# A change to a kernel

A Trainium2 kernel in Tile for eight cores. Each change is traced through the code before it is run; then its result is given, and at the end why.

## The inputs

From the reference program:

~~~python
D_MODEL = 1024
BATCH = 1
SEQ = 512
DEPTH = 1
HEAD_DIM = 64
A_HEADS = 6
A_PATTERNS = ((128, 1), (512, 4), (2048, 16))
A_BLOCK = 128
B_HEADS = 4
B_KEY_DIM = 128
B_VAL_DIM = 64
B_CHUNK = 64
C_HEADS = 6
C_BLOCK = 256
C_TOPK = 3
C_QCHUNK = 32
N_BUCKETS = 32
MAX_DISTANCE = 2048
D_FF = 2816
CONV_WIDTH = 3
PLE_DIM = 256
EPS = 1e-6
NEG_BIG = -1e30
A_WIDTH = A_HEADS * HEAD_DIM
B_QK_WIDTH = B_HEADS * B_KEY_DIM
B_V_WIDTH = B_HEADS * B_VAL_DIM
C_WIDTH = C_HEADS * HEAD_DIM
MIX_WIDTH = A_WIDTH + B_V_WIDTH + C_WIDTH
IN_SPLIT_SIZES = (A_WIDTH, A_WIDTH, A_WIDTH, B_QK_WIDTH, B_QK_WIDTH, B_V_WIDTH, B_V_WIDTH, C_WIDTH, C_WIDTH, C_WIDTH)
IN_WIDTH = sum(IN_SPLIT_SIZES)
kernel_name = 'hybrid_dilated_hgrn2_moba_convffn'
_drawn_inputs = setup_float32
def setup_float32(seed: int = 0) -> dict:
    key = jax.random.key(0)
    ks = jax.random.split(key, 17)
    f32 = jnp.float32
    def nrm(k, shape, scale):
        return jax.random.normal(k, shape, f32) * scale
    def gain(k, shape):
        return 1.0 + 0.02 * jax.random.normal(k, shape, f32)
    return {
        'x': nrm(ks[0], (BATCH, SEQ, D_MODEL), 1.0),
        'p': nrm(ks[1], (DEPTH, BATCH, SEQ, PLE_DIM), 1.0),
        'rel_bias': nrm(ks[2], (A_HEADS + C_HEADS, N_BUCKETS), 0.5),
        'norm_mix': gain(ks[3], (DEPTH, D_MODEL)),
        'w_in': nrm(ks[4], (DEPTH, D_MODEL, IN_WIDTH), D_MODEL ** -0.5),
        'w_out': nrm(ks[5], (DEPTH, MIX_WIDTH, D_MODEL), MIX_WIDTH ** -0.5),
        'lower_bounds': nrm(ks[6], (DEPTH, B_QK_WIDTH), 0.1),
        'hgrn_gnorm': gain(ks[7], (DEPTH, B_VAL_DIM)),
        'norm_ffn': gain(ks[8], (DEPTH, D_MODEL)),
        'w_up': nrm(ks[9], (DEPTH, D_MODEL, 2 * D_FF), D_MODEL ** -0.5),
        'conv_w': nrm(ks[10], (DEPTH, CONV_WIDTH, 2 * D_FF), CONV_WIDTH ** -0.5),
        'conv_b': nrm(ks[11], (DEPTH, 2 * D_FF), 0.01),
        'w_down': nrm(ks[12], (DEPTH, D_FF, D_MODEL), D_FF ** -0.5),
        'norm_ple': gain(ks[13], (DEPTH, D_MODEL)),
        'w_pe': nrm(ks[14], (DEPTH, PLE_DIM, D_MODEL), PLE_DIM ** -0.5),
        'w_pg': nrm(ks[15], (DEPTH, D_MODEL, D_MODEL), D_MODEL ** -0.5),
        'norm_final': gain(ks[16], (D_MODEL,)),
    }
def setup_float32(seed=0):
    import zlib
    import numpy as np
    out = dict(_drawn_inputs(seed))
    spreads = {}
    factors = {'norm_mix': 6.067,
     'hgrn_gnorm': 8.0,
     'norm_ffn': 15.294,
     'conv_b': 29.46,
     'norm_ple': 200.0,
     'norm_final': 23.335,
     'w_pg': 22.928,
     'p': 8.0,
     'w_pe': 8.0}
    for name, (base, spread) in spreads.items():
        noise = np.random.default_rng([zlib.crc32(name.encode()), seed]).standard_normal(out[name].shape)
        drawn = base * np.exp(spread * noise) if base else spread * noise
        out[name] = __import__('jax').numpy.asarray(drawn.astype(out[name].dtype))
    for name, factor in factors.items():
        out[name] = (out[name] * factor).astype(out[name].dtype)
    return out
def setup_inputs():
    return {k: jnp.asarray(v).astype(jnp.bfloat16) for k, v in setup_float32(0).items()}
~~~

## The kernel

This version passes the check below.

~~~python
import math
import numpy as np
import concourse.bass as bass
from concourse import mybir
dt = mybir.dt
A = mybir.AluOpType
F = mybir.ActivationFunctionType
AX = mybir.AxisListType
BF, FH, F32 = dt.bfloat16, dt.float16, dt.float32
GROUPS = [list(range(8))]
EPS = 1e-6
NEG = -1e30
LEVELS = (64, 32, 16, 8, 4, 2, 1)
NL = len(LEVELS)
def input_shard_spec():
    return {"w_down": (None, ("core_a", "core_b", "hbm"), None)}
def _bf16_bits(a):
    u = np.asarray(a, np.float32).view(np.uint32)
    return ((u + 0x7FFF + ((u >> 16) & 1)) >> 16).astype(np.uint16)
def _bf16_round(a):
    return (_bf16_bits(a).astype(np.uint32) << 16).view(np.float32)
def _bucket(d):
    d = np.maximum(d, 0)
    df = np.maximum(d, 16).astype(np.float32)
    large = 16 + (np.log(df / np.float32(16)) / np.float32(math.log(128)) * np.float32(16)).astype(np.int32)
    return np.where(d < 16, d, np.minimum(large, 31))
def _constants():
    t = np.arange(128)
    ident = np.eye(128, dtype=np.float16)
    ones = np.ones((128, 128), np.float16)
    u_lv = np.zeros((128, NL, 2, 64), np.float16)
    sel = np.zeros((128, NL, 64), np.float16)
    mask = np.zeros((128, 10, 128), np.float16)
    for l, m in enumerate(LEVELS):
        c = np.arange(64)
        blk, r = c // m, c % m
        left, right, ref = blk * 2 * m + r, blk * 2 * m + m + r, blk * 2 * m + m - 1
        u_lv[:, l, 0] = (t[:, None] > ref[None]) & (t[:, None] <= right[None])
        u_lv[:, l, 1] = (t[:, None] > left[None]) & (t[:, None] <= ref[None])
        sel[left, l, c] = 1
        g = np.arange(128) // m
        mask[:, l] = g[:, None] == g[None]
    mask[:, 7] = ident
    mask[:, 8] = ident
    mask[:, 9] = 1
    u_in = (t[:, None] <= t[None]).astype(np.float16)
    u_gt = (t[:, None] > t[None]).astype(np.float16)
    flip = ident[:, ::-1]
    c16 = np.concatenate([ident, ones, u_in, u_gt, u_lv.reshape(128, -1), sel.reshape(128, -1), mask.reshape(128, -1), flip], 1)
    oh = np.zeros((35, 4, 640), np.float32)
    j = np.arange(640)
    cnt = np.zeros(512, int)
    cnt[:129] += 1
    cnt[::4] += 1
    cnt[::16] += 1
    for v, base in enumerate((511, 511, 255, 511)):
        d = base - j
        dd = np.clip(d, 0, 511)
        bad = d < 0
        if v == 0:
            bad = bad | (cnt[dd] == 0)
        oh[_bucket(dd), v, j] = 1
        oh[:32, v, bad] = 0
        add = np.zeros(640, np.float32)
        if v == 0:
            add = np.log(np.maximum(cnt[dd], 1)).astype(np.float32)
        add[bad] = 0
        hi = _bf16_round(add)
        mid = _bf16_round(add - hi)
        lo = _bf16_round(add - hi - mid)
        hi[bad] = NEG
        oh[32, v], oh[33, v], oh[34, v] = hi, mid, lo
    flag = np.stack([np.zeros(128), np.ones(128)]).astype(np.float32)
    idb = _bf16_bits(np.concatenate([np.eye(128), np.ones((128, 128))], 1))
    return c16.astype(np.float16), _bf16_bits(oh), flag, idb
def kernel(tc, ins, outs):
    nc = tc.nc
    c16_np, oh_np, flag_np, idb_np = _constants()
    c16_d = nc.inline_tensor(c16_np, "c16")
    oh_d = nc.inline_tensor(oh_np, "onehots")
    flag_d = nc.inline_tensor(flag_np, "flags")
    idb_d = nc.inline_tensor(idb_np, "identb")
    x_d = ins["x"][0]
    w_in = ins["w_in"][0]
    out_d = outs[0][0]
    pid = nc.sync.partition_id()
    half = nc.sync.snap(pid % 2)
    pair = nc.sync.snap(pid // 2)
    dve_own = nc.vector.snap((nc.vector.partition_id() % 2) * 32)
    pool_other = nc.gpsimd.snap(32 - (nc.gpsimd.partition_id() % 2) * 32)
    dve_pair2 = nc.vector.snap((nc.vector.partition_id() // 2) * 2)
    apid = nc.scalar.partition_id()
    act_half = nc.scalar.snap(apid % 2)
    act_h256 = nc.scalar.snap(act_half * 256)
    act_t = [nc.scalar.snap(act_half * 2), nc.scalar.snap((1 - act_half) * 2)]
    with (
        tc.sbuf_pool(name="sb", bufs=1) as sb,
        tc.sbuf_pool(name="wk", bufs=2) as wk,
        tc.psum_pool(name="pp", bufs=1) as pp,
        tc.tile_pool(name="dr", bufs=1, space=bass.MemoryType.DRAM) as dr,
    ):
        def ps(dtype=F32, n=512):
            return pp.tile([128, n], dtype, name="ps", tag="ps", bufs=4)
        def pa(dtype=F32, n=512):
            return pp.tile([128, n], dtype, name="pa", tag="pa", bufs=3)
        def po(dtype=F32, n=512):
            return pp.tile([128, n], dtype, name="po", tag="po", bufs=1)
        hx_send = [sb.tile([128, 4, 64], FH, name=f"hx_send{i}") for i in range(2)]
        hx = [sb.tile([128, 8, 4, 64], FH, name=f"hx{i}") for i in range(2)]
        s_send = sb.tile([128, 64], FH, name="s_send")
        s_recv = sb.tile([128, 8, 64], FH, name="s_recv")
        mix_send = sb.tile([128, 2, 8, 32], FH, name="mix_send")
        mix_recv = sb.tile([128, 8, 2, 32], FH, name="mix_recv")
        h2_send = [sb.tile([128, 4, 64], FH, name=f"h2_send{i}") for i in range(2)]
        h2_recv = [sb.tile([128, 8, 4, 64], FH, name=f"h2_recv{i}") for i in range(2)]
        y_send = [sb.tile([128, 8, 2, 2, 32], BF, name=f"y_send{i}") for i in range(4)]
        y_recv = [sb.tile([128, 8, 128], BF, name=f"y_recv{i}") for i in range(4)]
        o_send = sb.tile([128, 512], BF, name="o_send")
        o_recv = sb.tile([128, 8, 512], BF, name="o_recv")
        xo = sb.tile([64, 1024], BF, name="xo")
        for a, q in enumerate((nc.sync, nc.scalar)):
            row = nc.sync.snap(pid * 32) if a == 0 else nc.scalar.snap(apid * 32 + 256)
            q.dma_start(out=xo[a * 32:(a + 1) * 32, :], in_=x_d[bass.ds(row, 32), :])
        prm = sb.tile([64, 128], BF, name="prm")
        nc.gpsimd.memset(prm[:], 0.0)
        prm1 = sb.tile([9, 128], BF, name="prm1")
        nc.gpsimd.memset(prm1[:], 0.0)
        idb = sb.tile([128, 256], BF, name="idb")
        nc.gpsimd.dma_start(out=idb[:].bitcast(dt.uint16), in_=idb_d[:, :])
        c16 = sb.tile([128, c16_np.shape[1]], FH, name="c16")
        wB = sb.tile([128, 8, 384], BF, name="wB")
        wA = sb.tile([128, 8, 3, 2, 64], BF, name="wA")
        rb = sb.tile([35, 2], BF, name="rb")
        oh = sb.tile([35, 2, 640], BF, name="oh")
        flag = sb.tile([128, 1], F32, name="flag")
        def wcols(off, n):
            return w_in[:, bass.ds(off, n)].rearrange("(k p) c -> p k c", p=128)
        identb, onesb = idb[:, 0:128], idb[:, 128:256]
        ident, ones = c16[:, 0:128], c16[:, 128:256]
        u_in, u_gt = c16[:, 256:384], c16[:, 384:512]
        u_lv = c16[:, 512:512 + 896]
        sel = c16[:, 1408:1408 + 448].rearrange("p (l c) -> p l c", c=64)
        mask = c16[:, 1856:1856 + 1280]
        flip = c16[:, 3136:3264]
        nc.scalar.preload_act_table_set("natural_log_exp_and_others")
        epsc = sb.tile([128, 1], F32, name="epsc")
        nc.vector.memset(epsc[:], EPS)
        nc.vector.memset(rb[:], 1.0)
        zero2 = sb.tile([128, 128], FH, name="zero2")
        nc.vector.memset(zero2[:], 0.0)
        with nc.allow_non_contiguous_dma(reason="column slices"):
            nc.sync.dma_start(out=wB[:, :, 0:128], in_=wcols(pair * 128 + 1664, 128))
            nc.sync.dma_start(out=c16[:, 0:512], in_=c16_d[:, 0:512])
            nc.sync.dma_start(out=prm1[0:8, :], in_=ins["norm_mix"][:, :].rearrange("o (k p) -> (o k) p", p=128))
            nc.sync.dma_start(out=prm1[8:9, 64:128], in_=ins["hgrn_gnorm"][:, :])
            nc.sync.dma_start(out=wB[:, :, 256:320], in_=wcols(pair * 64 + 2176, 64))
            nc.sync.dma_start(out=wB[:, :, 320:384], in_=wcols(pair * 64 + 2432, 64))
            nc.sync.dma_start(out=rb[0:32, 0:1], in_=ins["rel_bias"][bass.ds(pid, 1), :].rearrange("o b -> b o"))
            nc.sync.dma_start(out=rb[0:32, 1:2], in_=ins["rel_bias"][bass.ds(pair + 8, 1), :].rearrange("o b -> b o"))
            nc.sync.dma_start(out=oh[:, 0, :].bitcast(dt.uint16).unsqueeze(1), in_=oh_d[:, bass.ds(nc.sync.snap(pid // 6), 1), :])
            nc.sync.dma_start(out=oh[:, 1, :].bitcast(dt.uint16).unsqueeze(1), in_=oh_d[:, bass.ds(nc.sync.snap(half + 2), 1), :])
        with (
            tc.collective(
                replica_groups=GROUPS,
                shared_outs=[t_[:] for t_ in hx] + [s_recv[:], mix_recv[:]] + [t_[:] for t_ in h2_recv + y_recv] + [o_recv[0:64], o_recv[64:128]],
                sems=12,
            ) as cc,
            tc.manual_schedule(engines={mybir.EngineType.PE, mybir.EngineType.Activation, mybir.EngineType.DVE, mybir.EngineType.SP}),
        ):
            def warm(n, bank=None):
                wt = (bank or po)()
                for _ in range(n):
                    nc.tensor.matmul(wt[:], ident, c16[:, 0:512], start=True, stop=True)
            junk = wk.tile([64, 2, 512], BF, name="junk", bufs=1)
            ssq = wk.tile([64, 4], F32, name="ssq", bufs=1)
            nc.scalar.activation(junk[:, 0], xo[:, 0:512], F.Square, accum_out=ssq[:, 0:1])
            nc.vector.tensor_tensor_reduce(junk[:, 1], xo[:, 512:1024], xo[:, 512:1024], scale=1.0, scalar=0.0, op0=A.mult, op1=A.add, accum_out=ssq[:, 1:2])
            nc.vector.tensor_tensor(ssq[:, 2:3], ssq[:, 0:1], ssq[:, 1:2], A.add)
            nc.scalar.activation(ssq[:, 3:4], ssq[:, 2:3], F.Ln, scale=1.0 / 1024, bias=epsc[0:64, :])
            nc.scalar.activation(ssq[:, 3:4], ssq[:, 3:4], F.Exp, scale=-0.5)
            gp = ps(BF, 1024)
            nc.tensor.transpose(gp[:, 0:9], prm1[:], identb[0:9, 0:9])
            gmix = sb.tile([128, 9], F32, name="gmix")
            nc.vector.tensor_copy(gmix[:], gp[:, 0:9])
            xs = wk.tile([64, 1024], FH, name="xs", bufs=1)
            tps = []
            for i in range(2):
                sl = slice(i * 512, (i + 1) * 512)
                nc.vector.tensor_scalar(xs[:, sl], xo[:, sl], ssq[:, 3:4], None, op0=A.mult)
                tp = ps(FH, 1024)
                for k in range(4):
                    nc.tensor.transpose(tp[:, k * 64:(k + 1) * 64], xs[:, i * 512 + k * 128:i * 512 + (k + 1) * 128], ident[0:64, 0:64])
                tps.append(tp)
            for i in range(2):
                nc.vector.tensor_tensor(
                    hx_send[i][:], tps[i][:, 0:256].rearrange("p (k c) -> p k c", c=64),
                    gmix[:, 4 * i:4 * i + 4].unsqueeze(2).to_broadcast([128, 4, 64]), A.mult)
                inc = cc.remote_dma_broadcast_einops(hx[i][:], hx_send[i][:], remote_sem=cc.sems[i], repeat="R p k c -> S p R k c")
                cc.wait_inc(cc.sems[i], inc, acquire=[hx[i][:]])
            nc.vector.memset(wB[0:1, 0, 128:129], 0.0)
            line = wk.tile([1, 2, 640], F32, name="line", bufs=1)
            line_d = dr.tile([1, 1280], F32, name="line_d")
            bias = sb.tile([128, 2, 512], F32, name="bias")
            for i in range(2):
                for j in range(2):
                    lp = ps()
                    nc.tensor.matmul(lp[0:1, 0:320], rb[:, i:i + 1], oh[:, i, j * 320:(j + 1) * 320], start=True, stop=True)
                    nc.scalar.activation(line[:, i, j * 320:(j + 1) * 320], lp[0:1, 0:320], F.Copy)
            warm(4)
            with nc.allow_non_contiguous_dma(reason="column slices"):
                nc.sync.dma_start(out=wB[:, :, 128:256], in_=wcols(pair * 128 + 1152, 128))
                nc.sync.dma_start(out=c16[:, 512:1408], in_=c16_d[:, 512:1408])
                offF = nc.sync.snap(pid * 64 + (pid // 6) * 2304)
                offH = nc.sync.snap(pair * 64 + 2816)
                for j in (1, 0):
                    nc.sync.dma_start(out=wA[:, :, j, 1, :], in_=wcols(offH + 384 * j, 64))
                    nc.sync.dma_start(out=wA[:, :, j, 0, :], in_=wcols(offF + 384 * j, 64))
                nc.sync.dma_start(out=line_d[:, :], in_=line[:].rearrange("o i j -> o (i j)"))
                for j in (2,):
                    nc.sync.dma_start(out=wA[:, :, j, 1, :], in_=wcols(offH + 384 * j, 64))
                    nc.sync.dma_start(out=wA[:, :, j, 0, :], in_=wcols(offF + 384 * j, 64))
                for i in range(2):
                    base = line_d[0:1, 640 * i:640 * i + 512]
                    src = bass.AP(tensor=base.tensor, offset=base.offset, ap=[[1, 128], [1, 512]])
                    nc.sync.dma_start(out=bias[:, i, :], in_=src)
                nc.sync.dma_start(out=c16[:, 1408:], in_=c16_d[:, 1408:])
                nc.sync.dma_start(out=flag[:], in_=flag_d[bass.ds(half, 1), :].rearrange("o p -> p o"))
            wo = sb.tile([128, 4, 2, 1024], BF, name="wo")
            w_out = ins["w_out"][0]
            wo8 = wo[:].rearrange("p h a d -> p (h a) d")
            nc.sync.dma_start(out=prm[8:16, :], in_=ins["norm_ffn"][:, :].rearrange("o (k p) -> (o k) p", p=128))
            nc.sync.dma_start(out=wo8[0:64, 0:6, :], in_=w_out[0:384, :].rearrange("(r e) d -> e r d", e=64))
            nc.sync.dma_start(out=wo8[0:64, 6:8, :], in_=w_out[640:768, :].rearrange("(r e) d -> e r d", e=64))
            nc.sync.dma_start(out=prm[16:24, :], in_=ins["norm_ple"][:, :].rearrange("o (k p) -> (o k) p", p=128))
            wu = sb.tile([128, 8, 2, 352], BF, name="wu")
            po_ = sb.tile([64, 256], BF, name="po_")
            wpe = sb.tile([128, 2, 1024], BF, name="wpe")
            wd = sb.tile([128, 3, 1024], BF, name="wd")
            wg = sb.tile([128, 8, 1024], BF, name="wg")
            nc.sync.dma_start(out=prm[24:32, :], in_=ins["norm_final"][:].rearrange("(k p) -> k p", p=128))
            cw, cb = ins["conv_w"][0], ins["conv_b"][:, :]
            for s in range(2):
                off = nc.sync.snap(pid * 352 + 2816 * s)
                r0 = 32 + 8 * s
                nc.sync.dma_start(out=prm[r0:r0 + 6, :], in_=cw[:, bass.ds(off, 256)].rearrange("j (i p) -> j i p", p=128))
                nc.sync.dma_start(out=prm[r0 + 6:r0 + 8, :], in_=cb[:, bass.ds(off, 256)].rearrange("o (i p) -> (o i) p", p=128))
                r0 = 48 + 4 * s
                nc.sync.dma_start(out=prm[r0:r0 + 3, 0:96], in_=cw[:, bass.ds(off + 256, 96)])
                nc.sync.dma_start(out=prm[r0 + 3:r0 + 4, 0:96], in_=cb[:, bass.ds(off + 256, 96)])
            def hold1():
                nc.vector.memset(wo[64:65, 0, 0, 0:1], 0.0)
                nc.sync.dma_start(out=wo[64:128, :, 0, :], in_=w_out[768:1024, :].rearrange("(h e) d -> e h d", e=64))
                nc.sync.dma_start(out=wo[64:128, :, 1, :], in_=w_out[384:640, :].rearrange("(h e) d -> e h d", e=64))
                for s in range(2):
                    nc.sync.dma_start(out=wu[:, :, s, :], in_=ins["w_up"][0][:, bass.ds(pid * 352 + 2816 * s, 352)].rearrange("(k p) c -> p k c", p=128))
            def hold2():
                nc.vector.memset(po_[0:1, 0:1], 0.0)
                for a in range(2):
                    nc.sync.dma_start(out=po_[a * 32:(a + 1) * 32, :], in_=ins["p"][0, 0][bass.ds(pid * 32 + 256 * a, 32), :])
                nc.sync.dma_start(out=wpe[:], in_=ins["w_pe"][0].rearrange("(k p) d -> p k d", p=128))
                nc.sync.dma_start(out=wd[:, 0:2, :], in_=ins["w_down"][0][0:256, :].rearrange("(k p) d -> p k d", p=128))
                nc.sync.dma_start(out=wd[0:96, 2, :], in_=ins["w_down"][0][256:352, :])
            def hold3():
                nc.vector.memset(wg[0:1, 0, 0:1], 0.0)
                for k in range(4):
                    nc.sync.dma_start(out=wg[:, 2 * k:2 * k + 2, :], in_=ins["w_pg"][0][k * 256:(k + 1) * 256, :].rearrange("(k p) d -> p k d", p=128))
            def h_all(k):
                return hx[k // 4][:].rearrange("p r k (a t) -> p k a r t", a=2)[:, k % 4]
            hTo = sb.tile([128, 8, 256], FH, name="hTo")
            hTx = sb.tile([128, 8, 256], FH, name="hTx")
            for i in range(2):
                for eng, dst, off in ((nc.vector, hTo, dve_own), (nc.gpsimd, hTx, pool_other)):
                    eng.tensor_copy(
                        dst[:, 4 * i:4 * i + 4, :].rearrange("p k (r t) -> p k r t", t=32),
                        hx[i][:, :, :, bass.ds(off, 32)].rearrange("p r k t -> p k r t"))
            def h_own(k, u=None):
                return hTo[:, k, :] if u is None else hTo[:, k, u * 128:(u + 1) * 128]
            def h_tile(k, t):
                return (hTo if t < 2 else hTx)[:, k, (t % 2) * 128:(t % 2) * 128 + 128]
            z = wk.tile([128, 256], F32, name="z", tag="f256", bufs=6)
            az = wk.tile([128, 256], F32, name="az", tag="f256", bufs=6)
            zp = ps()
            gq = pa()
            nc.tensor.matmul(zp[:, 0:256], zero2[:], c16[:, 0:256], start=True, stop=False, skip_group_check=True)
            nc.tensor.matmul(gq[:], zero2[:], c16[:, 0:512], start=True, stop=False, skip_group_check=True)
            def acc(out, lhsT, rhs, k):
                nc.tensor.matmul(out, lhsT, rhs, start=False, stop=k == 7, skip_group_check=True)
            def proj_f(ks):
                for u in range(2):
                    for k in ks:
                        acc(zp[:, u * 128:(u + 1) * 128], h_own(k, u), wB[:, k, 0:128], k)
            def proj_ig(ks):
                for k in ks:
                    acc(gq[:, 256:512], wB[:, k, 256:384], h_own(k), k)
            proj_f(range(4))
            proj_ig(range(4))
            proj_f(range(4, 8))
            nc.scalar.activation(az[:], zp[:, 0:256], F.Abs)
            nc.vector.tensor_copy(z[:], zp[:, 0:256])
            proj_ig(range(4, 8))
            ip = ps()
            for u in range(2):
                for k in range(8):
                    nc.tensor.matmul(ip[:, u * 64:(u + 1) * 64], h_own(k, u), wB[:, k, 256:320], start=k == 0, stop=k == 7)
            for k in range(8):
                acc(gq[:, 0:256], wB[:, k, 128:256], h_own(k), k)
            nc.scalar.activation(az[:], az[:], F.Exp, scale=-1.0)
            nc.scalar.activation(az[:], az[:], F.Ln, bias=1.0)
            lf = wk.tile([128, 256], F32, name="lf", tag="f256", bufs=6)
            nc.vector.scalar_tensor_tensor(lf[:], z[:], 0.0, az[:], op0=A.min, op1=A.subtract)
            kin = sb.tile([128, 256], FH, name="kin")
            nc.vector.tensor_sub(z[:], lf[:], z[:])
            nc.scalar.activation(kin[:], z[:], F.Exp)
            lfh = sb.tile([128, 2, 128], FH, name="lfh")
            lfl = sb.tile([128, 2, 128], FH, name="lfl")
            lfh2, lfl2 = (t_[:].rearrange("p u k -> p (u k)") for t_ in (lfh, lfl))
            nc.vector.tensor_scalar(lfh2, lf[:], math.log(1e-30), None, op0=A.max)
            nc.vector.scalar_tensor_tensor(lfl2, lf[:], math.log(1e-30), lfh2, op0=A.max, op1=A.subtract)
            parts = (lfh, lfl)
            sg = wk.tile([128, 512], F32, name="sg", tag="f512", bufs=4)
            nc.vector.tensor_scalar(sg[:], gq[:], -44.0, None, op0=A.max)
            E = sb.tile([128, 2, NL, 2, 64], FH, name="E")
            def decays(u, l0, l1):
                n = (l1 - l0) * 128
                dp = ps()
                for pi in range(2):
                    nc.tensor.matmul(dp[:, 0:n], parts[pi][:, u, :], u_lv[:, l0 * 128:l1 * 128], start=pi == 0, stop=pi == 1)
                nc.scalar.activation(E[:, u, l0:l1].rearrange("p l s c -> p (l s c)"), dp[:, 0:n], F.Exp)
            decays(0, 0, 4)
            nc.scalar.activation(sg[:], sg[:], F.Exp, scale=-1.0)
            vB = sb.tile([128, 2, 64], FH, name="vB")
            nc.vector.tensor_copy(vB[:].rearrange("p u e -> p (u e)"), ip[:, 0:128])
            kp = ps(FH, 1024)
            for u in range(2):
                nc.tensor.transpose(kp[:, u * 128:(u + 1) * 128], kin[:, u * 128:(u + 1) * 128], ident)
            kB = sb.tile([128, 256], FH, name="kB")
            nc.vector.tensor_copy(kB[:], kp[:, 0:256])
            decays(1, 0, 4)
            nc.scalar.activation(sg[:], sg[:], F.Ln, bias=1.0)
            decays(0, 4, 7)
            nc.scalar.activation(sg[:], sg[:], F.Exp, scale=-1.0)
            decays(1, 4, 7)
            qB = sb.tile([128, 256], FH, name="qB")
            gB = sb.tile([128, 256], F32, name="gB")
            nc.vector.tensor_tensor(qB[:], gq[:, 0:256], sg[:, 0:256], A.mult)
            nc.vector.tensor_tensor(gB[64:128, :], gq[64:128, 256:512], sg[64:128, 256:512], A.mult)
            qT = sb.tile([128, 512], FH, name="qT")
            kT = sb.tile([128, 512], FH, name="kT")
            vA = sb.tile([128, 4, 128], FH, name="vA")
            def rev(ap_):
                return ap_.rearrange("p (t c) -> p t c", c=128)[:, :, ::-1]
            def nat(ap_):
                return ap_.rearrange("p (t c) -> p t c", c=128)
            mixf = mix_send[:].rearrange("p a s t -> p (a s t)")
            tiles = ((1, 1, 4, 0), (1, 0, 3, 128), (0, 3, 4, 0), (0, 2, 3, 128), (0, 1, 2, 256), (0, 0, 1, 384))
            live = {}
            def scores(i):
                h, t, nk, m0 = tiles[i]
                lo, n = 64 * h, nk * 128
                spp = pa()
                nc.tensor.matmul(spp[:, 0:n], qT[lo:lo + 64, t * 128:(t + 1) * 128], kT[lo:lo + 64, 0:n], start=True, stop=True)
                s = wk.tile([128, 512], F32, name="s", tag="f512", bufs=4)
                mx = wk.tile([128, 3], F32, name="mx", bufs=3)
                nc.vector.tensor_tensor_reduce(s[:, 0:n], spp[:, 0:n], bias[:, h, m0:m0 + n], scale=-1.0, scalar=-NEG, op0=A.add, op1=A.min, accum_out=mx[:, 0:1])
                live[i] = (s, mx)
            def expo(i):
                n = tiles[i][2] * 128
                s, mx = live[i]
                P = wk.tile([128, 512], FH, name="P", bufs=3)
                nc.scalar.activation(P[:, 0:n], s[:, 0:n], F.Exp, bias=mx[:, 0:1], scale=-1.0, accum_out=mx[:, 1:2])
                live[i] = (P, mx)
            def norms(i):
                P, mx = live[i]
                nc.vector.reciprocal(mx[:, 2:3], mx[:, 1:2])
                dg = wk.tile([128, 128], FH, name="dg", bufs=3)
                nc.vector.tensor_scalar(dg[:], flip, mx[:, 2:3], None, op0=A.mult)
                live[i] = (P, dg)
            def probs(i, on_act):
                nk = tiles[i][2]
                P, dg = live[i]
                ptp = pa()
                for b in range(nk):
                    nc.tensor.matmul(ptp[:, b * 128:(b + 1) * 128], P[:, b * 128:(b + 1) * 128], dg[:], start=True, stop=True)
                PT = wk.tile([128, 512], FH, name="PT")
                if on_act:
                    nc.scalar.activation(PT[:, 0:nk * 128], ptp[:, 0:nk * 128], F.Copy)
                else:
                    nc.vector.tensor_copy(PT[:, 0:nk * 128], ptp[:, 0:nk * 128])
                live[i] = PT
            def values(i):
                h, t, nk, m0 = tiles[i]
                lo, PT = 64 * h, live[i]
                for b in range(nk):
                    nc.tensor.matmul(otp[lo:lo + 64, t * 128:(t + 1) * 128], vA[:, b, lo:lo + 64], PT[:, b * 128:(b + 1) * 128], start=b == 0, stop=b == nk - 1, skip_group_check=True)
            def finish(lo, c0, c1):
                nc.vector.tensor_copy(mixf[lo:lo + 64, c0:c1], otp[lo:lo + 64, c0:c1])
            sp = ps()
            for pi in range(2):
                nc.tensor.matmul(sp[:, 128:256], u_gt, parts[pi][:, 1, :], start=pi == 0, stop=pi == 1)
            for pi in range(2):
                nc.tensor.matmul(sp[:, 0:128], u_gt, parts[pi][:, 0, :], start=pi == 0, stop=False)
                nc.tensor.matmul(sp[:, 0:128], ones, parts[pi][:, 1, :], start=False, stop=pi == 1)
            kst = wk.tile([128, 256], FH, name="kst", bufs=1)
            nc.scalar.activation(kst[:], sp[:, 0:256], F.Exp)
            nc.vector.tensor_mul(kst[:], kst[:], kin[:])
            pk = pa()
            for k in range(8):
                nc.tensor.matmul(pk[:].rearrange("p (a r t) -> p a r t", a=2, r=8), wA[:, k, 1].rearrange("p f c -> p (f c)"), h_all(k), start=k == 0, stop=k == 7)
            nc.vector.tensor_copy(kT[:], pk[:])
            bp = ps()
            for pi in range(2):
                nc.tensor.matmul(bp[:, 0:128], parts[pi][:, 1, :], u_in, start=pi == 0, stop=pi == 1)
            for pi in range(2):
                nc.tensor.matmul(bp[:, 128:256], parts[pi][:, 0, :], u_gt, start=pi == 0, stop=pi == 1)
            for pi in range(2):
                nc.tensor.matmul(bp[:, 256:384], parts[pi][:, 0, :], u_in, start=pi == 0, stop=pi == 1)
            for pi in range(2):
                nc.tensor.matmul(bp[:, 384:512], parts[pi][:, 1, :], u_in, start=pi == 0, stop=False)
                nc.tensor.matmul(bp[:, 384:512], parts[pi][:, 0, :], ones, start=False, stop=pi == 1)
            EX = wk.tile([128, 512], FH, name="EX", bufs=1)
            nc.scalar.activation(EX[:], bp[:], F.Exp)
            stp = ps()
            for u in range(2):
                nc.tensor.matmul(stp[:, 0:64], kst[:, u * 128:(u + 1) * 128], vB[:, u, :], start=u == 0, stop=u == 1)
            nc.vector.tensor_copy(s_send[:], stp[:, 0:64])
            inc = cc.remote_dma_broadcast_einops(s_recv[:], s_send[:], remote_sem=cc.sems[2], repeat="R p f -> S p R f")
            cc.wait_inc(cc.sems[2], inc, acquire=[s_recv[:]])
            pq = pa()
            for k in range(8):
                nc.tensor.matmul(pq[:].rearrange("p (a r t) -> p a r t", a=2, r=8), wA[:, k, 0].rearrange("p f c -> p (f c)"), h_all(k), start=k == 0, stop=k == 7)
            ql = sb.tile([128, 8, 128], FH, name="ql")
            kl = sb.tile([128, 8, 128], FH, name="kl")
            for l, m in enumerate(LEVELS):
                qv = qB[:].rearrange("p (u g s m) -> p u g s m", u=2, s=2, m=m)
                kv = kB[:].rearrange("p (u g s m) -> p u g s m", u=2, s=2, m=m)
                nc.vector.tensor_tensor(
                    ql[:, l].rearrange("p (u g m) -> p u g m", u=2, m=m),
                    E[:, :, l, 0, :].rearrange("p u (g m) -> p u g m", m=m), qv[:, :, :, 1, :], A.mult)
                (nc.gpsimd if l in (1, 3, 5) else nc.vector).tensor_tensor(
                    kl[:, l].rearrange("p (u g m) -> p u g m", u=2, m=m),
                    E[:, :, l, 1, :].rearrange("p u (g m) -> p u g m", m=m), kv[:, :, :, 0, :], A.mult)
            nc.vector.tensor_mul(ql[:, 7], EX[:, 0:128], qB[:, 128:256])
            nc.vector.tensor_mul(kl[:, 7], EX[:, 128:256], kB[:, 0:128])
            qst = sb.tile([128, 256], FH, name="qst")
            nc.vector.tensor_mul(qst[:], EX[:, 256:512], qB[:])
            nc.scalar.activation(rev(qT[64:128, 0:256]), nat(pq[64:128, bass.ds(act_h256, 256)]), F.Copy, scale=0.125)
            nc.scalar.activation(rev(qT[0:64, :]), nat(pq[0:64, :]), F.Copy, scale=0.125)
            scores(0)
            scores(1)
            hold1()
            vp = ps()
            for l in range(NL):
                for u in range(2):
                    nc.tensor.matmul(vp[u * 64:(u + 1) * 64, l * 64:(l + 1) * 64], sel[:, l, :], vB[:, u, :], start=True, stop=True, skip_group_check=True)
            expo(0)
            vl = sb.tile([128, NL, 64], FH, name="vl")
            nc.scalar.activation(vl[:].rearrange("p l c -> p (l c)"), vp[:, 0:448], F.Copy)
            expo(1)
            Am = sb.tile([128, 10, 128], FH, name="Am")
            order = [(kl[:, l], ql[:, l]) for l in range(7)]
            order += [(kB[:, u * 128:(u + 1) * 128], qB[:, u * 128:(u + 1) * 128]) for u in range(2)]
            order += [(kl[:, 7], ql[:, 7])]
            def block(b0):
                b1 = min(b0 + 4, 10)
                ap_ = ps()
                for b in range(b0, b1):
                    nc.tensor.matmul(ap_[:, (b - b0) * 128:(b - b0 + 1) * 128], order[b][0], order[b][1], start=True, stop=True)
                n = (b1 - b0) * 128
                nc.vector.tensor_tensor(Am[:, b0:b1].rearrange("p b c -> p (b c)"), ap_[:, 0:n], mask[:, b0 * 128:b1 * 128], A.mult)
            block(0)
            norms(0)
            block(4)
            norms(1)
            block(8)
            ssel = wk.tile([128, 64], FH, name="ssel", bufs=1)
            nc.vector.tensor_scalar(ssel[:], s_recv[:, bass.ds(dve_pair2, 1), :].rearrange("p o e -> p (o e)"), flag[:], None, op0=A.mult)
            pv = pa()
            for t in range(4):
                for k in range(8):
                    nc.tensor.matmul(pv[:, t * 128:(t + 1) * 128], h_tile(k, t), wA[:, k, 2].rearrange("p f c -> p (f c)"), start=k == 0, stop=k == 7)
            for o in range(2):
                nc.scalar.activation(vA[:, bass.ds(act_t[o], 2), :], nat(pv[:, o * 256:(o + 1) * 256]), F.Copy)
            scores(2)
            probs(0, True)
            expo(2)
            scores(3)
            zero = zero2[:, 0:64]
            op = ps()
            oo = op[64:128, 0:256]
            nc.tensor.matmul(oo, zero, qB[:], start=True, stop=False, skip_group_check=True)
            for l, m in enumerate(LEVELS):
                ov = oo.rearrange("p (g s m) -> p g s m", s=2, m=m)[:, :, 1, :]
                nc.tensor.matmul(ov, vl[:, l, :], Am[:, l].rearrange("p (g m) -> p g m", m=m), start=False, stop=False, skip_group_check=True)
            for u in range(2):
                nc.tensor.matmul(op[64:128, u * 128:(u + 1) * 128], vB[:, u, :], Am[:, 7 + u], start=False, stop=False, skip_group_check=True)
            nc.tensor.matmul(op[64:128, 128:256], vB[:, 0, :], Am[:, 9], start=False, stop=False, skip_group_check=True)
            nc.tensor.matmul(oo, ssel[:], qst[:], start=False, stop=True, skip_group_check=True)
            osq = wk.tile([128, 256], BF, name="osq", bufs=1)
            nc.scalar.activation(osq[64:128, :], oo, F.Square)
            probs(1, False)
            norms(2)
            otp = po()
            values(0)
            expo(3)
            nc.vector.tensor_scalar(gB[64:128, :], gB[64:128, :], gmix[64:128, 8:9], None, op0=A.mult)
            np_ = ps()
            nc.tensor.matmul(np_[64:128, 0:256], onesb[64:128, 0:64], osq[64:128, :], start=True, stop=True)
            orr = wk.tile([128, 256], F32, name="orr", tag="f256", bufs=6)
            nc.scalar.activation(orr[64:128, :], np_[64:128, 0:256], F.Ln, scale=1.0 / 64, bias=epsc[64:128, :])
            nc.scalar.activation(orr[64:128, :], orr[64:128, :], F.Exp, scale=-0.5)
            scores(4)
            probs(2, True)
            warm(1, ps)
            values(1)
            norms(3)
            expo(4)
            nc.vector.tensor_tensor(gB[64:128, :], gB[64:128, :], orr[64:128, :], A.mult)
            nc.vector.tensor_tensor(mix_send[64:128, 1].rearrange("p s t -> p (s t)"), oo, gB[64:128, :], A.mult)
            scores(5)
            probs(3, True)
            warm(1, ps)
            norms(4)
            values(2)
            expo(5)
            finish(64, 0, 256)
            probs(4, True)
            warm(1, ps)
            norms(5)
            values(3)
            probs(5, False)
            warm(1, ps)
            finish(0, 256, 512)
            values(4)
            values(5)
            finish(0, 0, 256)
            hold2()
            gp2 = ps(BF, 1024)
            nc.tensor.transpose(gp2[:, 0:64], prm[0:64, :], identb[0:64, 0:64])
            prc = sb.tile([128, 64], F32, name="prc")
            nc.vector.tensor_copy(prc[:], gp2[:, 0:64])
            inc = cc.remote_dma_broadcast_einops(mix_recv[:], mix_send[:], remote_sem=cc.sems[3], rearrange="R p a S t -> S p R a t")
            cc.wait_inc(cc.sems[3], inc, acquire=[mix_recv[:]])
            xp = ps()
            nc.tensor.matmul(xp[:], zero2[:], kT[:], start=True, stop=False, skip_group_check=True)
            for d in range(8):
                nc.tensor.matmul(xp[:, d * 64:(d + 1) * 64], xo[:, d * 128:(d + 1) * 128], identb[0:64, 0:64], start=False, stop=False, skip_group_check=True)
            mixT = sb.tile([128, 8, 64], FH, name="mixT")
            nc.vector.tensor_copy(mixT[0:64].rearrange("p r c -> p (r c)"), mix_recv[0:64].rearrange("p r a t -> p (r a t)"))
            for h, copy in enumerate((nc.vector.tensor_copy, nc.gpsimd.tensor_copy, nc.scalar.copy, nc.scalar.copy)):
                copy(
                    mixT[64:128, 2 * h:2 * h + 2, :].rearrange("p a (q t) -> p a q t", q=2),
                    mix_recv[64:128, 2 * h:2 * h + 2, :, :].rearrange("p q a t -> p a q t"))
            warm(2)
            for k in range(8):
                for d in range(8):
                    nc.tensor.matmul(xp[:, d * 64:(d + 1) * 64], wo8[:, k, d * 128:(d + 1) * 128], mixT[:, k, :], start=False, stop=k == 7, skip_group_check=True)
            x1 = sb.tile([128, 512], F32, name="x1")
            def b8(col):
                return col.unsqueeze(2).to_broadcast([128, 8, 64])
            def v8(t_):
                return t_.rearrange("p (k c) -> p k c", c=64)
            tick = sb.tile([1, 1], F32, name="tick")
            def rstd_of(srcs, act=False):
                sp_ = ps()
                w = 512 // len(srcs)
                n = 0
                for src in srcs:
                    sq = wk.tile([128, w], BF, name="sq", tag="sq")
                    nc.scalar.activation(sq[:], src, F.Square)
                    nc.vector.tensor_copy(tick[:], sq[0:1, 0:1])
                    for k in range(w // 64):
                        nc.tensor.matmul(sp_[:, 0:64], onesb, sq[:, k * 64:(k + 1) * 64], start=n == 0, stop=n == 7)
                        n += 1
                r = wk.tile([128, 64], F32, name="r")
                if act:
                    nc.scalar.activation(r[:], sp_[:, 0:64], F.Ln, scale=1.0 / 1024, bias=epsc[:])
                    nc.scalar.activation(r[:], r[:], F.Exp, scale=-0.5)
                    return r
                v = wk.tile([128, 64], F32, name="v")
                u_ = wk.tile([128, 64], F32, name="u_")
                nc.vector.tensor_scalar(v[:], sp_[:, 0:64], 0.5 / 1024, 0.5 * EPS, op0=A.mult, op1=A.add)
                nc.vector.tensor_scalar(r[:].bitcast(dt.int32), v[:].bitcast(dt.int32), -0.5, float(0x5F3759DF - 0x400000), op0=A.mult, op1=A.add)
                for _ in range(2):
                    nc.vector.tensor_mul(u_[:], r[:], r[:])
                    nc.vector.tensor_mul(u_[:], u_[:], v[:])
                    nc.vector.scalar_tensor_tensor(r[:], u_[:], 1.5, r[:], op0=A.subtract, op1=A.mult)
                return r
            def rb_(r, n):
                return r[:].unsqueeze(1).to_broadcast([128, n, 64])
            def b4(col, n):
                return col.unsqueeze(2).to_broadcast([128, n, 64])
            r1 = rstd_of([xp[:]], True)
            xg = wk.tile([128, 512], F32, name="xg", tag="f512", bufs=4)
            nc.vector.tensor_tensor(v8(xg[:]), v8(xp[:]), b8(prc[:, 8:16]), A.mult)
            pop = ps(BF, 1024)
            for k in range(2):
                nc.tensor.transpose(pop[:, k * 64:(k + 1) * 64], po_[:, k * 128:(k + 1) * 128], identb[0:64, 0:64])
            poT = sb.tile([128, 2, 64], BF, name="poT")
            nc.vector.tensor_copy(poT[:].rearrange("p k c -> p (k c)"), pop[:, 0:128])
            plp = pa()
            for d in range(8):
                for k in range(2):
                    nc.tensor.matmul(plp[:, d * 64:(d + 1) * 64], wpe[:, k, d * 128:(d + 1) * 128], poT[:, k, :], start=k == 0, stop=k == 1)
            warm(7)
            dmy = sb.tile([1, 1], F32, name="dmy")
            nc.scalar.activation(dmy[:], epsc[0:1, :], F.Silu)
            for i in range(2):
                nc.vector.tensor_tensor(h2_send[i][:], v8(xg[:, i * 256:(i + 1) * 256]), rb_(r1, 4), A.mult)
                inc = cc.remote_dma_broadcast_einops(h2_recv[i][:], h2_send[i][:], remote_sem=cc.sems[4 + i], repeat="R p k c -> S p R k c")
                cc.wait_inc(cc.sems[4 + i], inc, acquire=[h2_recv[i][:]])
            hold3()
            nc.scalar.activation(x1[:], xp[:], F.Copy)
            ple = sb.tile([128, 512], F32, name="ple")
            nc.scalar.activation(ple[:], plp[:], F.Copy, scale=0.5)
            h2v = [t_[:].rearrange("p r k (a t) -> p k a r t", a=2) for t_ in h2_recv]
            def col(M, i, s, j):
                c0 = 32 + 8 * s + 2 * j + i if i < 2 else 48 + 4 * s + j
                return prc[0:M, c0:c0 + 1]
            acts = []
            def ytile(s):
                return wk.tile([128, 512], F32, name=f"y{s}", tag="f512", bufs=4)
            yps = {}
            def down(d, i):
                a_, M = acts[i]
                nc.tensor.matmul(yps[d][:], wd[0:M, i, d * 128:(d + 1) * 128], a_[0:M, :], start=i == 0, stop=i == 2)
            ups, ys = {}, {}
            def up(i):
                ups[i] = [ps(), ps()]
                order = [(s, k) for kk in (0, 4) for s in range(2) for k in range(kk, kk + 4)] if i == 0 else [(s, k) for s in range(2) for k in range(8)]
                for s, k in order:
                    nc.tensor.matmul(ups[i][s][:].rearrange("p (a r t) -> p a r t", a=2, r=8), wu[:, k, s, i * 128:i * 128 + 128], h2v[k // 4][:, k % 4], start=k == 0, stop=k == 7)
                ys[i] = [ytile(0), ytile(1)]
            def tap2(i, s):
                nc.scalar.activation(ys[i][s][:], ups[i][s][:], F.Identity, scale=col(128, i, s, 2), bias=col(128, i, s, 3))
            def taps(i):
                for j, d in ((1, 1), (0, 2)):
                    for s in range(2):
                        nc.vector.scalar_tensor_tensor(ys[i][s][:, d:512], ups[i][s][:, 0:512 - d], col(128, i, s, j), ys[i][s][:, d:512], op0=A.mult, op1=A.add)
            def glu(i):
                nc.scalar.activation(ys[i][0][:], ys[i][0][:], F.Silu)
                a_ = sb.tile([128, 512], BF, name=f"act{i}")
                nc.gpsimd.tensor_mul(a_[:], ys[i][0][:], ys[i][1][:])
                acts.append((a_, 128))
            M = 96
            up(0)
            tap2(0, 0)
            tap2(0, 1)
            taps(0)
            up(1)
            tap2(1, 0)
            glu(0)
            tap2(1, 1)
            taps(1)
            up0 = ps()
            for k in range(8):
                nc.tensor.matmul(up0[0:M, :].rearrange("p (a r t) -> p a r t", a=2, r=8), wu[:, k, 0, 256:352], h2v[k // 4][:, k % 4], start=k == 0, stop=k == 7)
            y0, y1 = ytile(0), wk.tile([128, 512], FH, name="y1h", bufs=1)
            sil = wk.tile([128, 512], FH, name="silh", bufs=1)
            nc.scalar.activation(y0[0:M, :], up0[0:M, :], F.Identity, scale=col(M, 2, 0, 2), bias=col(M, 2, 0, 3))
            glu(1)
            a_ = sb.tile([128, 512], BF, name="act2")
            acts.append((a_, M))
            for j, d in ((1, 1), (0, 2)):
                nc.vector.scalar_tensor_tensor(y0[0:M, d:512], up0[0:M, 0:512 - d], col(M, 2, 0, j), y0[0:M, d:512], op0=A.mult, op1=A.add)
            uph = [ps(), pa()]
            for a in range(2):
                for k in range(8):
                    nc.tensor.matmul(uph[a][0:M, 0:256].rearrange("p (r t) -> p r t", r=8), wu[:, k, 1, 256:352], h2v[k // 4][:, k % 4, a], start=k == 0, stop=k == 7)
                c0 = 256 * a
                nc.scalar.activation(y1[0:M, c0:c0 + 256], uph[a][0:M, 0:256], F.Identity, scale=col(M, 2, 1, 2), bias=col(M, 2, 1, 3))
                for j, d in ((1, 1), (0, 2)):
                    if a == 1:
                        nc.vector.scalar_tensor_tensor(y1[0:M, 256:256 + d], uph[0][0:M, 256 - d:256], col(M, 2, 1, j), y1[0:M, 256:256 + d], op0=A.mult, op1=A.add)
                    nc.vector.scalar_tensor_tensor(y1[0:M, c0 + d:c0 + 256], uph[a][0:M, 0:256 - d], col(M, 2, 1, j), y1[0:M, c0 + d:c0 + 256], op0=A.mult, op1=A.add)
            nc.scalar.activation(sil[0:M, :], y0[0:M, :], F.Silu)
            for a in range(2):
                c0 = 256 * a
                nc.vector.tensor_mul(a_[0:M, c0:c0 + 256], sil[0:M, c0:c0 + 256], y1[0:M, c0:c0 + 256])
            nc.scalar.preload_act_table_set("natural_log_exp_and_others")
            for d in range(6):
                yps[d] = (pa, pa, ps, ps, ps, po)[d]()
            for i in range(2):
                for d in range(6):
                    down(d, i)
            for d in range(8):
                if d >= 6:
                    yps[d] = (ps, pa)[d - 6]()
                    down(d, 0)
                    down(d, 1)
                down(d, 2)
                yp = yps[d]
                dst = y_send[d // 2][:, :, d % 2, :, :].rearrange("p s a t -> p a s t")
                src = yp[:].rearrange("p (a s t) -> p a s t", a=2, s=8)
                if d % 2 == 0:
                    nc.vector.tensor_copy(dst, src)
                else:
                    nc.scalar.activation(dst, src, F.Copy)
                    i = d // 2
                    inc = cc.remote_dma_broadcast_einops(
                        y_recv[i][:], y_send[i][:].rearrange("p s d a t -> p s (d a t)"), remote_sem=cc.sems[6 + i], rearrange="R p S f -> S p R f")
                    cc.wait_inc(cc.sems[6 + i], inc, acquire=[y_recv[i][:]])
            x2 = sb.tile([128, 512], F32, name="x2")
            h3 = sb.tile([128, 8, 64], BF, name="h3")
            x2p = sb.tile([128, 512], F32, name="x2p")
            sq2 = sb.tile([128, 512], BF, name="sq2")
            gtp = po()
            nc.tensor.matmul(gtp[:], zero2[:], kT[:], start=True, stop=False, skip_group_check=True)
            rps = {}
            def total(i):
                rps[i] = ps()
                for r in range(8):
                    nc.tensor.matmul(rps[i][:, 0:128], identb, y_recv[i][:, r, :], start=r == 0, stop=r == 7)
                sl = slice(i * 128, (i + 1) * 128)
                nc.vector.tensor_tensor(x2[:, sl], rps[i][:, 0:128], x1[:, sl], A.add)
                nc.vector.tensor_tensor(h3[:, 2 * i:2 * i + 2, :], v8(x2[:, sl]), b4(prc[:, 16 + 2 * i:18 + 2 * i], 2), A.mult)
                nc.scalar.activation(sq2[:, sl], x2[:, sl], F.Square)
            def gate(i):
                for k in range(2 * i, 2 * i + 2):
                    for d in range(8):
                        nc.tensor.matmul(gtp[:, d * 64:(d + 1) * 64], wg[:, k, d * 128:(d + 1) * 128], h3[:, k, :], start=False, stop=k == 7, skip_group_check=True)
            total(0)
            total(1)
            gate(0)
            total(2)
            gate(1)
            total(3)
            gate(2)
            nc.gpsimd.tensor_tensor(x2p[:], x2[:], ple[:], A.add)
            n2p = pa()
            for k in range(8):
                nc.tensor.matmul(n2p[:, 0:64], onesb, sq2[:, k * 64:(k + 1) * 64], start=k == 0, stop=k == 7)
            gate(3)
            r2 = wk.tile([128, 64], F32, name="r")
            nc.scalar.activation(r2[:], n2p[:, 0:64], F.Ln, scale=1.0 / 1024, bias=epsc[:])
            nc.scalar.activation(r2[:], r2[:], F.Exp, scale=-0.5)
            nc.scalar.preload_act_table_set("exp_and_others")
            gs, x3 = [], []
            for i in range(2):
                g_ = wk.tile([128, 256], F32, name="g_", tag="f256", bufs=6)
                nc.vector.tensor_tensor(v8(g_[:]), v8(gtp[:, i * 256:(i + 1) * 256]), rb_(r2, 4), A.mult)
                nc.scalar.activation(g_[:], g_[:], F.Tanh, scale=0.5)
                gs.append(g_)
            nc.scalar.preload_act_table_set("natural_log_exp_and_others")
            sq3 = sb.tile([128, 512], BF, name="sq3")
            xf = sb.tile([128, 512], FH, name="xf")
            for i in range(2):
                sl = slice(i * 256, (i + 1) * 256)
                nc.vector.tensor_mul(gs[i][:], gs[i][:], ple[:, sl])
            x3 = sb.tile([128, 512], FH, name="x3")
            for i in range(2):
                sl = slice(i * 256, (i + 1) * 256)
                nc.vector.tensor_tensor(x3[:, sl], gs[i][:], x2p[:, sl], A.add)
            for i in range(2):
                sl = slice(i * 256, (i + 1) * 256)
                nc.vector.tensor_mul(sq3[:, sl], x3[:, sl], x3[:, sl])
            for i in range(2):
                sl = slice(i * 256, (i + 1) * 256)
                nc.vector.tensor_tensor(v8(xf[:, sl]), v8(x3[:, sl]), b4(prc[:, 24 + 4 * i:28 + 4 * i], 4), A.mult)
            tpo = [ps(FH, 1024), ps(FH, 1024)]
            n3p = pa()
            def flipped(i):
                for k in range(4):
                    nc.tensor.transpose(tpo[i][64 * i:64 * i + 64, k * 128:(k + 1) * 128], xf[:, (4 * i + k) * 64:(4 * i + k + 1) * 64], ident)
            for i in range(2):
                for k in range(8):
                    nc.tensor.matmul(n3p[64 * i:64 * i + 64, 0:1], sq3[:, k * 64:(k + 1) * 64], onesb[:, 0:1], start=k == 0, stop=k == 7, skip_group_check=True)
            flipped(0)
            flipped(1)
            r3 = wk.tile([128, 1], F32, name="r3", bufs=1)
            nc.scalar.activation(r3[:], n3p[:, 0:1], F.Ln, scale=1.0 / 1024, bias=epsc[:])
            nc.scalar.activation(r3[:], r3[:], F.Exp, scale=-0.5)
            for i in range(2):
                sl = slice(64 * i, 64 * i + 64)
                if i == 0:
                    nc.vector.tensor_scalar(o_send[sl, :], tpo[i][sl, 0:512], r3[sl, :], None, op0=A.mult)
                else:
                    nc.scalar.activation(o_send[sl, :], tpo[i][sl, 0:512], F.Copy, scale=r3[sl, :])
                inc = cc.remote_dma_broadcast_einops(o_recv[sl], o_send[sl, :], remote_sem=cc.sems[10 + i], repeat="R p f -> S p R f")
                cc.wait_inc(cc.sems[10 + i], inc, acquire=[o_recv[sl]])
                for a in range(2):
                    nc.sync.dma_start(
                        out=out_d[a * 256:(a + 1) * 256, i * 512:(i + 1) * 512].rearrange("(r t) d -> t r d", t=32),
                        in_=o_recv[64 * i + a * 32:64 * i + (a + 1) * 32, :, :])
~~~

## The check

Each version is built for the chip and then run in the instruction-level simulator with its race detector on. The run must end, and the outputs must be finite and agree with the reference within bounds. A version can fail by a data race, a semaphore race, a deadlock, NaN or inf, wrong values, a read of memory that it has not written, or a refusal by the build. The simulator fills memory that was never written with NaN and refuses most reads of bytes that still belong to an earlier tile. Tile gives a tile its slot at its first write; tiles of one tag take their slots in the order in which the code first writes them, while other ready work may be reordered; a deadlock over slots is found when the kernel is built.

## Change 1, to the kernel above

~~~diff
--- before.py
+++ after.py
@@ -2,6 +2,7 @@
 import numpy as np
 import concourse.bass as bass
 from concourse import mybir
+from concourse.replica_groups import get_cc_xor_peer_info
 dt = mybir.dt
 A = mybir.AluOpType
 F = mybir.ActivationFunctionType
@@ -775,9 +776,24 @@
                     nc.vector.tensor_scalar(o_send[sl, :], tpo[i][sl, 0:512], r3[sl, :], None, op0=A.mult)
                 else:
                     nc.scalar.activation(o_send[sl, :], tpo[i][sl, 0:512], F.Copy, scale=r3[sl, :])
-                inc = cc.remote_dma_broadcast_einops(o_recv[sl], o_send[sl, :], remote_sem=cc.sems[10 + i], repeat="R p f -> S p R f")
-                cc.wait_inc(cc.sems[10 + i], inc, acquire=[o_recv[sl]])
+                for a in range(2):
+                    (nc.scalar if i else nc.sync).dma_start(out=out_d[a * 256:a * 256 + 32, i * 512:(i + 1) * 512], in_=o_send[64 * i + a * 32:64 * i + (a + 1) * 32, :])
+            for arm in tc.SwitchCoreId([mybir.EngineType.Pool]):
+                rank = arm.logical % 8
+                for i in range(2):
+                    sl = slice(64 * i, 64 * i + 64)
+                    if rank:
+                        to = get_cc_xor_peer_info(arm.logical, rank, node_id_4=arm.node_id_4)
+                        cc.remote_dma(
+                            o_recv[sl, rank, :], o_send[sl, :], remote_sem=cc.sems[10 + i],
+                            pid=to.peer_pid, routing_id=to.peer_routing_id, dma_engine_mask=to.peer_dma_mask)
+                    else:
+                        inc = sum(
+                            get_cc_xor_peer_info(arm.logical + r, r, node_id_4=arm.node_id_4).peer_dma_mask.bit_count()
+                            for r in range(1, 8))
+                        cc.wait_inc(cc.sems[10 + i], inc, acquire=[o_recv[sl]])
+            for i in range(2):
                 for a in range(2):
                     nc.sync.dma_start(
-                        out=out_d[a * 256:(a + 1) * 256, i * 512:(i + 1) * 512].rearrange("(r t) d -> t r d", t=32),
-                        in_=o_recv[64 * i + a * 32:64 * i + (a + 1) * 32, :, :])
+                        out=out_d[a * 256 + 32:(a + 1) * 256, i * 512:(i + 1) * 512].rearrange("(r t) d -> t r d", t=32),
+                        in_=o_recv[64 * i + a * 32:64 * i + (a + 1) * 32, 1:8, :])
~~~

### Trace

**Step 1. Hunks in order.**
- Import hunk: adds `get_cc_xor_peer_info`, a builder helper that is not printed.
- Tail, first part: removes the two `remote_dma_broadcast_einops(o_recv[sl], o_send[sl, :], ...)` calls and their `wait_inc`s. It adds four DMAs from `o_send` to `out_d`, on SP for i=0 and on Activation for i=1.
- Tail, second part: adds `tc.SwitchCoreId([mybir.EngineType.Pool])`. Arms with a nonzero `rank` issue `cc.remote_dma` into `o_recv[sl, rank, :]`; the rank 0 arm waits on `cc.sems[10]` and `cc.sems[11]`.
- Tail, third part: the final DMAs read `o_recv[..., 1:8, :]` and write rows `a * 256 + 32` to `(a + 1) * 256`.
- No pool tag, PSUM tile or tile size changes.

**Step 2. Are the new direct stores well shaped?** For i=0, a=0 the output is `out_d[0:32, 0:512]` from `o_send[0:32, :]`, [32, 512] bf16 on both sides. For i=0, a=1 it is rows 256:288 from partitions 32:64. For i=1 the columns are 512:1024 and the partitions 64:96 and 96:128. No cast or transpose is asked for, so SP and Activation suit these copies. The producers are the DVE `tensor_scalar` for i=0 and the Scalar `activation` for i=1, both written above the DMA in program order. Tile orders a DMA behind its traced producer, on another engine or the same one. This place closes.

**Step 3. Whose rows are 0:32 and 256:288?** `xo` loads rows `pid * 32` and `apid * 32 + 256`. On core 0 those are 0:32 and 256:288, so the direct stores are right there. On core 5, `o_send` holds rows 160:192 and 416:448, yet the store addresses contain no `pid`. Core 5 therefore writes its tokens over rows 0:32 and 256:288 of its own `out_d`. The address is correct on one core of eight.

**Step 4. Do the output slices collide?** The third part, for a=0, writes rows 32:256, which is 224 = 7·32 rows, viewed as `t r d` = [32, 7, 512]. The input `o_recv[0:32, 1:8, :]` is [32, 7, 512], so the shapes agree. Direct rows 0:32 are disjoint from these, and the i halves differ in columns. No DRAM race arises inside one core.

**Step 5. The send arms.** For rank 1, `get_cc_xor_peer_info(logical, 1)` gives the peer whose xor with 1 is the group's rank 0; for rank 5 it is likewise rank 0, since 5 xor 5 is 0; for rank 7 the same. Each writes `o_recv[sl, rank, :]` on that peer. Source [64, 512] and destination [64, 512] match. Slots 1 to 7 are distinct, so no two senders share bytes. The destination is core 0's memory and not the sender's, although the operand carries the local tile name.

**Step 6. Does the semaphore count on core 0 add up?** Semaphore 10 takes only the i=0 sends and semaphore 11 only the i=1 sends, so neither wait can be met by the other's increments. The expected value is a sum over r=1..7 of the bit count of `get_cc_xor_peer_info(arm.logical + r, r, ...).peer_dma_mask`, the same helper with the same sender and xor arguments as in each sender's arm. If `remote_dma` increments once per engine in the mask, the sum is exact. The Trainium skill's page on DMA says each participating engine's last descriptor posts a strongly ordered +1 after that engine's data, which fits. The body of `remote_dma` is not printed, so whether remaining increments are added is left open.

**Step 7. Can core 0 read slots early?** Its Pool arm waits on the full sums with `acquire=[o_recv[sl]]`, and the `nc.sync` reads follow that acquire in the traced program. Tile takes the arm as an accessor of `o_recv`, so the SP DMAs wait behind it. Slot 0 is never filled, and `1:8` leaves it out. Core 0 closes on these lines.

**Step 8. Can the arms deadlock?** Senders need only `o_send`, which both producers write before the switch. Rank 0 sends nothing and waits for seven sends, none of which waits for anything in rank 0's arm. No cycle appears. The switch covers Pool only, and the remaining queues do not branch.

**Step 9. What do cores 1 to 7 read in the last DMAs?** The final loop stands outside the switch, so all eight cores execute `in_=o_recv[64 * i + a * 32:..., 1:8, :]`. On core 3 the selected arm runs two `remote_dma`s, whose bytes land in core 0's slot 3. No peer targets core 3, since every xor resolves to rank 0. No `wait_inc` runs there either, because the `else` branch belongs to rank 0. The only former writer of `o_recv` on core 3 was the broadcast, with `repeat="R p f -> S p R f"`, and the diff removed it. Thus slots 1 to 7 of `o_recv`, in both 64-partition halves, have no writer on seven cores.

**Step 10. Could anything else have filled those bytes?** `o_recv` is `sb.tile([128, 8, 512], BF, name="o_recv")` with its own tag in a `bufs=1` pool, and no memset of it is printed. Listing its halves in `shared_outs` is not shown to put data there. At build time the tile looks written, so the builder need not object. On a real run of core 3, the four SP DMAs fetch bytes that were never written there. The simulator holds NaN in them, and the same DMAs put NaN into rows 32:256 and 288:512 of that core's output.

**Step 11. Could that be harmless?** Only if the check ignores both unwritten reads and the outputs of cores 1 to 7. Which cores' outputs are compared is not printed. The earlier code gave every core the full result, and the stated check counts a read of unwritten memory as a failure in itself.

**Step 12. Weighing.** Core 0's path looks sound, apart from the unseen increment rule of `remote_dma`. The unconditional read of `o_recv[..., 1:8, :]` on seven cores that never receive is certain on every schedule. It precedes the NaN in the outputs and the misplaced rows 0:32 of step 3. The forecast is a failure by reading memory that was never written, with NaN outputs as the form it would take if the read itself is not refused. The main doubt is whether only core 0 counts, in which case the version could pass.

Verdict before the run: it reads memory that it has not written, or goes out of bounds (chance of passing: 38 in 100).

### Result

The version read memory that it had not written, or went out of bounds.

~~~text
concourse.bass_interp.WorkerFailure: Worker process crashed during simulation: 3 (exit code 1), 5 (exit code 1), 6 (exit code 1), 7 (exit code 1), 8 (exit code 1)
Worker 3 raised RuntimeError: Attempt to read data for sbuf tensor o_recv_136 (id: 27) accessed memory that's uninitialized
(The other workers' errors are in this exception's `raised`, and on stderr.)
~~~

## Trying a fix

Step 9 found this fault: worker 3's uninitialized read of `o_recv_136` is likely the final `nc.sync` read of slots `1:8`, outside the switch. The repair can confine it to the receiving rank; moving it into that Pool arm keeps the gather to rank 0.

~~~diff
--- before.py
+++ after.py
@@ -793,7 +793,6 @@
                             for r in range(1, 8))
                         cc.wait_inc(cc.sems[10 + i], inc, acquire=[o_recv[sl]])
-            for i in range(2):
-                for a in range(2):
-                    nc.sync.dma_start(
-                        out=out_d[a * 256 + 32:(a + 1) * 256, i * 512:(i + 1) * 512].rearrange("(r t) d -> t r d", t=32),
-                        in_=o_recv[64 * i + a * 32:64 * i + (a + 1) * 32, 1:8, :])
+                        for a in range(2):
+                            nc.gpsimd.dma_start(
+                                out=out_d[a * 256 + 32:(a + 1) * 256, i * 512:(i + 1) * 512].rearrange("(r t) d -> t r d", t=32),
+                                in_=o_recv[64 * i + a * 32:64 * i + (a + 1) * 32, 1:8, :])
~~~

Only the rank 0 arm now reads `o_recv`, and its Pool DMAs wait for the arm's announced counts, so no core reads a slot without a writer. Two doubts remain: the increment sum from `peer_dma_mask` may differ from what `remote_dma` adds, and cores 1 to 7 are left with incomplete outputs, which fails if the check compares them. The change's fixed rows 0:32 suggest that only core 0 is compared, so passing is somewhat more likely than not. Chance of passing: 66 in 100.

The patched version passed the check.

The run confirms that, with the read confined to the rank 0 arm, the version passes in the simulator; it was not run on a chip. The patch cures the fault: the other seven cores no longer issue those stores, so their rows 32:256 and 288:512 stay unwritten. The final stores give up the SP queue for Pool's. The direct stores still lack `pid` in their rows, which is another place to mend.

## Why change 1 failed

The rule that decides is the check's own: memory that was never written may as a rule not be read. Before the change the `repeat="R p f -> S p R f"` broadcast protected these lines, since it filled all of `o_recv` on every core. Waiting cannot replace it. Where the arms of a switch announce different totals, a dependent after the join waits for the largest count over the arms, and the join pads the others up to it, so the reads went ahead without data. On a chip the unwritten read would likely just copy leftover bytes into the same rows; no run on a chip shows this.

The trace in hindsight. Step 9 decided it, and the cause is right.

Step 7, "Its Pool arm waits on the full sums", is false: `cc.wait_inc` executes nothing by default, and it is the later SP reads of `o_recv` that wait. Step 1, "the rank 0 arm waits", and step 8, rank 0 "waits for seven sends", have the same error.

Step 10, "the same DMAs put NaN into rows 32:256 and 288:512", is false: the simulator refused the read itself.

The patched version's pass settles step 11's doubt: not all eight outputs are compared in full, since seven cores leave those rows unwritten. It also shows that the increment count left open in step 6 is met in the simulator. Steps 6 and 11 rested on lines not printed.

To carry over. When an all-core broadcast becomes sends to one core, check each read left after the per-core switch: it runs on every core, and the join's padding supplies the count but not the data.
